# A change to a kernel

A Trainium2 kernel in raw Bass. Each change is traced through the code before it is run; then its result is given, and at the end why.

## The inputs

From the reference program:

~~~python
D_MODEL = 1024
BATCH = 1
SEQ = 256
DEPTH = 1
CHUNK = 64
EPS = 1e-6
N_BRANCH = 2
CONV_DIM = D_MODEL
CONV_WIDTH = 3
SSM_EXPAND = 2
D_SSM = SSM_EXPAND * D_MODEL
SSM_HEAD_DIM = 64
SSM_HEADS = D_SSM // SSM_HEAD_DIM
SSM_GROUPS = 8
SSM_STATE = 128
SSM_CONV_WIDTH = 4
SSM_CONV_DIM = D_SSM + 2 * SSM_GROUPS * SSM_STATE
DT_MIN = 1e-3
DT_MAX = 1e-1
D_FF = 4 * D_MODEL
N_MOD = 6
HEAD_DIM = 64
FOX_HEADS = 8
DIFF_HEADS = 4
FOX_WIDTH = FOX_HEADS * HEAD_DIM
DIFF_WIDTH = DIFF_HEADS * 2 * HEAD_DIM
MIX_WIDTH = FOX_WIDTH + DIFF_WIDTH
IN_WIDTH = 3 * FOX_WIDTH + FOX_HEADS + 3 * DIFF_WIDTH
D_FF_2 = ((8 * D_MODEL // 3 + 255) // 256) * 256
BLOCK_Q = 128
_drawn_inputs = setup_inputs
def setup_inputs(seed=0):
    out = dict(first_inputs(seed))
    for name, value in second_inputs(seed + 1).items():
        if name != "x":
            out[name + "_2"] = value
    return out
def setup_inputs(seed=0):
    import zlib
    import numpy as np
    out = dict(_drawn_inputs(seed))
    spreads = {}
    factors = {'ssm_conv_b': 8.0,
     'd_skip': 7.037,
     'ssm_norm_w': 3.275,
     'ln1_g_2': 8.0,
     'ln2_g_2': 8.0,
     'b_f_2': 8.0,
     'fox_qk_g_2': 8.0,
     'diff_qk_g_2': 8.0,
     'diff_lam_2': 3.197,
     'diff_norm_g_2': 26.428}
    for name, (base, spread) in spreads.items():
        noise = np.random.default_rng([zlib.crc32(name.encode()), seed]).standard_normal(out[name].shape)
        drawn = base * np.exp(spread * noise) if base else spread * noise
        out[name] = __import__('jax').numpy.asarray(drawn.astype(out[name].dtype))
    for name, factor in factors.items():
        out[name] = (out[name] * factor).astype(out[name].dtype)
    return out
~~~

## The kernel

This version passes the check below. Parts that the changes do not touch are left out, as marked.

~~~python
from contextlib import ExitStack
import numpy as np
import concourse.bass as bass
from concourse import mybir
F32 = mybir.dt.float32
F32R = mybir.dt.float32r
I32 = mybir.dt.int32
ALU = mybir.AluOpType
ACT = mybir.ActivationFunctionType
AX_X = mybir.AxisListType.X
P = 128
T = 256
TT = T // P
D = 1024
KB = D // P
CW = 256
NB = CW // P
DSSM = 2 * D
HEADS = 32
GROUPS = 8
HD = 64
DFF1 = 4 * D
# ... lines 23 to 26 left out
NRAW, NHL, NACC, NF = 3, 3, 3, 4
STAGGER = 448
C2_GAP = 4
NA0 = 2 * D // CW
U1, YC, YS, MG, U2, HID, U3, MX, U4, HID2 = 0, 8, 16, 32, 40, 48, 80, 88, 96, 104
class Step:
    def __init__(self, kind, j, part, kts, cols, act, kt0=0, k=0, nk=1):
        self.kind, self.j, self.part, self.kts, self.cols = kind, j, part, kts, cols
# ... lines 35 to 40 left out
        self.full = kts * cols == KB * CW
        self.tile = None
def plan():
    steps = []
    def add(kind, j, w, r0, rows, c0, cols, act, kt0=0, k=0, nk=1):
        steps.append(Step(kind, j, (w, r0, rows, c0, cols), rows // P, cols, act, kt0, k, nk))
    w_in = "w_in"
    GL, CB, CC, CX, Z, XBC = 0, 2 * D, 3 * D, 4 * D, 5 * D, 5 * D + DSSM
    DT = XBC + DSSM + 2 * GROUPS * P
    add("dt", 0, w_in, 0, D, DT, HEADS, U1)
    for j in range(16):
        add("xbc", j, w_in, 0, D, XBC + (2 * j + 16) % 32 * P, CW, U1)
    for j in range(4):
        add("cc", j, w_in, 0, D, CC + j * CW, CW, U1)
        add("cx", j, w_in, 0, D, CX + j * CW, CW, U1)
        add("cb", j, w_in, 0, D, CB + j * CW, CW, U1)
    def gated_conv(j):
        add("gc", j, w_in, 0, D, GL + j * CW, CW, U1)
        add("co", j, "w_conv_out", 0, D, j * CW, CW, YC)
    for j in range(2):
        gated_conv(j)
    for j in range(8):
        add("z", j, w_in, 0, D, Z + j * CW, CW, U1)
    for j in range(2, 4):
        gated_conv(j)
    for j in range(4):
        add("gs", j, w_in, 0, D, GL + D + j * CW, CW, U1)
        for k in range(2):
            add("so", j, "w_ssm_out", k * D, D, j * CW, CW, YS, k * KB, k, 2)
    for j in range(4):
        add("wo", j, "w_o", 0, D, j * CW, CW, MG)
    for j in range(DFF1 // CW):
        add("up", j, "w_up", 0, D, j * CW, CW, U2)
    for j in range(4):
        for k in range(4):
            add("dn", j, "w_down", k * D, D, j * CW, CW, HID, k * KB, k, 4)
    w2 = "w_in_2"
    for kind, j, c0 in (("dq", 0, 1544), ("dk", 0, 2056), ("dv", 0, 2568), ("fg", 0, 1536),
                        ("dq", 1, 1800), ("dk", 1, 2312), ("dv", 1, 2824),
                        ("fq", 0, 0), ("fk", 0, 512), ("fq", 1, 256), ("fk", 1, 768), ("fv", 0, 1024), ("fv", 1, 1280)):
        add(kind, j, w2, 0, D, c0, 8 if kind == "fg" else CW, U3)
    for j in range(4):
        add("o2", j, "w_out_2", 0, D, j * CW, CW, MX)
    for j in range(DFF2 // CW):
        add("gt", j, "w_gate_2", 0, D, j * CW, CW, U4)
        add("u2", j, "w_up_2", 0, D, j * CW, CW, U4)
    for j in range(4):
        for k, rows in enumerate((D, D, DFF2 - 2 * D)):
            add("d2", j, "w_down_2", k * D, rows, j * CW, CW, HID2, k * KB, k, 3)
    g = 0
    for s in steps:
# ... lines 92 to 97 left out
    for n, s in enumerate(steps):
        if s.kind in ("dt", "up", "dq", "gt") and s.j == 0:
            s.group = 3 if s.kind == "dt" else 2
            for m in range(1, s.group):
                steps[n + m].group = 0
    turn = 0
    spare = {}
    for n, s in enumerate(steps):
        if s.k:
            s.banks = steps[n - 1].banks
            continue
        s.banks = []
        for nb in range(NB):
# ... lines 111 to 116 left out
        if s.group == 3:
            spare[n + 1], spare[n + 2] = [None, "M0"], ["M1", "M2"]
# ... lines 119 to 121 left out
    for s in steps:
        s.tile = counts[s.full]
        counts[s.full] += 1
    return steps
def tile_rows(w, part, kts):
    name, r0, rows, c0, cols = part
    return w[name][0][r0:r0 + rows, c0:c0 + cols].reshape(kts, P, cols).transpose(1, 0, 2).reshape(P, kts * cols)
N_VEC = 3 * HEADS + 8 + 4 * HD
def param_rows(w):
    rows = np.zeros((3, P, P), np.float32)
    at = 0
    for name in ("ln1", "ln2", "b_ada", "b_ada_2"):
        v = w[name].reshape(-1, P)
# ... lines 135 to 137 left out
    for name in ("conv_w", "ssm_norm_w", "final_norm", "ln1_g_2", "ln2_g_2", "ssm_conv_b"):
        v = w[name].reshape(-1, P)
# ... lines 140 to 142 left out
        v = w[name][0]
        rows[1, at:at + 2, 0:HD] = v
        rows[1, at:at + 2, HD:P] = v
        at += 2
    rows[1, at:at + 1] = w["diff_norm_g_2"]
# ... lines 148 to 154 stand in the diff
    first = {}
    for n, s in enumerate(steps):
        first.setdefault((s.kind, s.j, s.k), n)
    start_of = {}
    for n, s in enumerate(steps):
        start_of.setdefault(s.kind, n)
    QK_ORDER = [(s.kind, s.j) for s in steps if s.kind in ("dq", "dk", "fq", "fk")]
# ... lines 162 to 164 left out
    NCOL = 12 * KB - NB * NA0
    C2COL = 48 - NB * NA0
# ... lines 167 to 171 left out
    def col_ready(c):
        return col_step[c - NB * NA0 - 1] + 2
# ... lines 174 to 180 left out
    stream = [("ada", 0), ("ada", 1), ("ada", 2), ("step", 0), ("step", 1), ("ada", 3), ("ada", 4), ("step", 2)]\
        + [("ada", n) for n in range(5, NA0)]
    for n in range(3, NS):
# ... lines 184 to 186 left out
    with ExitStack() as ctx, ExitStack() as programs:
        def sb(name, shape, dt=F32, stack=ctx):
            return stack.enter_context(nc.sbuf_tensor(name, shape, dt))
# ... lines 190 to 195 left out
        S = Sems()
        raw = sb("raw", [P, NRAW, KB, CW])
        w_hi = sb("w_hi", [P, NHL, KB, CW], F32R)
        w_lo = sb("w_lo", [P, NHL, KB, CW], F32R)
# ... lines 200 to 202 left out
        arena = ExitStack()
        xs = sb("xs", [P, 16, T], F32, arena)
        bct = sb("bct", [P, 16, T], F32, arena)
        xdt = sb("xdt", [P, TT, DSSM], F32, arena)
        ych = sb("ych", [P, KB, T], F32R, arena)
        ycl = sb("ycl", [P, KB, T], F32R, arena)
        mc = sb("mc", [P, KB, T], F32, arena)
        arena.close()
        arena = ExitStack()
        sb("skip_xs", [P, 16, T], F32, arena)
        ysh = sb("ysh", [P, 16, T], F32R, arena)
        ysl = sb("ysl", [P, 16, T], F32R, arena)
        arena.close()
        arena = ExitStack()
        hidh = sb("hidh", [P, 32, T], F32R, arena)
        hidl = sb("hidl", [P, 32, T], F32R, arena)
        arena.close()
        arena = ExitStack()
        qk = sb("qk", [P, 16, T], F32, arena)
        v = sb("v", [P, TT, D], F32, arena)
        mxh = sb("mxh", [P, KB, T], F32R, arena)
        mxl = sb("mxl", [P, KB, T], F32R, arena)
# ... lines 225 to 234 stand in the diff
        gain = sb("gain", [P, 5, KB])
        small = sb("small", [P, 16])
        ident = sb("ident", [P, P])
        ones = sb("ones", [P, P])
        blk64 = sb("blk64", [P, P])
# ... lines 240 to 258 left out
        arena = ExitStack()
        cum_t = sb("cum_t", [P, 3 * P], F32R, arena)
        arena.close()
        maps = sb("maps", [P, 3 * 2 * 3 * P])
        seg, ex, sc = (maps[:, i * 6 * P:(i + 1) * 6 * P].rearrange("p (a b) -> p a b", b=3 * P) for i in range(3))
        colw = sb("colw", [P, 2, D])
# ... lines 265 to 275 left out
        dt_sb = sb("dt_sb", [P, TT, HEADS])
        dta = sb("dta", [P, TT, 2 * HEADS])
        nac = sb("nac", [P, TT, HEADS])
        hb = par_all[:, 3 * P:3 * P + 3 * HEADS].rearrange("p (a b) -> p a b", b=HEADS)
# ... lines 280 to 285 stand in the diff
        acc = [ctx.enter_context(nc.psum_tensor(f"acc{i}", [P, 512], F32)) for i in range(NACC)]
        M0, M1, M2, M3, M4 = (ctx.enter_context(nc.psum_tensor(f"m{i}", [P, 512], F32)) for i in range(5))
        BANK = {f"acc{i}": b for i, b in enumerate(acc)} | {"M0": M0, "M1": M1, "M2": M2}
        ln_cols, ada_b = par[:, 0, 0:16], par[:, 0, 16:112]
# ... lines 290 to 292 left out
        SH = [mod[:, 0:8], mod[:, 24:32], None, mod[:, 48:56], mod[:, 72:80]]
        SCL = [mod[:, 8:16], mod[:, 32:40], None, mod[:, 56:64], mod[:, 80:88]]
        GATE = [mod[:, 16:24], mod[:, 40:48], mod[:, 64:72], mod[:, 88:96]]
# ... lines 296 to 298 left out
        def dest(i):
            for base, hi, lo, n0 in ((HID2, hidh, hidl, 0), (U4, uh, ul, 0), (MX, mxh, mxl, None), (U3, uh, ul, 0),
                                     (HID, hidh, hidl, 0), (U2, uh, ul, 0), (MG, ych, ycl, 0), (YS, ysh, ysl, 0),
                                     (YC, ych, ycl, 0), (U1, uh, ul, 0)):
                if i >= base:
                    b = i - base
                    if n0 is None:
                        b = (b + 4) % 8
                    return hi[:, b, :], lo[:, b, :]
        def operands(base):
# ... lines 309 to 318 stand in the diff
                return "qk_raw", NB * QK_ORDER.index((s.kind, s.j)) + nb + 1
            return {
                "dt": ("dt_z", nb + 1), "fg": ("fg_z", nb + 1), "xbc": ("conv_done", i + 1), "cc": ("cc_out", i + 1),
                "cx": ("cx_in", i + 1), "cb": ("f_ready", YC + i + 1), "gc": ("gate", i + 1), "gs": ("gate", 9 + i),
# ... lines 323 to 346 left out
        def split_late(n):
            return I0 <= n < start_of["o2"]
# ... lines 349 to 351 left out
        for s_ in steps:
            unfinished.append(unfinished[-1] + (not s_.last))
        def wait_step(eng, n):
            if steps[n].last:
                eng.wait_ge(S("acc_ready"), steps[n].g + NB)
            else:
                eng.wait_ge(S("part_done"), unfinished[n + 1])
        block = programs.enter_context(nc.Block())
        @block.sync
# ... lines 361 to 366 stand in the diff
                    if n == C2COL:
                        sp.wait_ge(S("col_sum"), n)
                        sp.dma_start(cact[:, :], a["c_rows"][1:2, :].to_broadcast([P, D])).then_inc(S("c2_in"), 16)
                    if n >= 2:
                        sp.wait_ge(S("col_sum"), n - 1)
                    sp.dma_start(colw[:, n % 2, :], a["ada_cols"][n]).then_inc(S(f"col_in{n % 2}"), 16)
                    continue
# ... lines 374 to 387 stand in the diff
            sp.wait_ge(S("out_done"), 16 * KB)
        @block.gpsimd
        def _(pool):
            pool.memset(ident[:, :], 0.0).then_inc(S("pc"), 1)
            pool.memset(ones[:, :], 1.0).then_inc(S("pc"), 1)
            pool.memset(blk64[:, :], 0.0).then_inc(S("pc"), 1)
            pool.memset(tri[:, :], 1.0).then_inc(S("pc"), 1)
            pool.memset(mask_st[:, :], 0.0).then_inc(S("pc"), 1)
            pool.memset(mask_ts[:, :], 0.0).then_inc(S("pc"), 1)
            pool.memset(eps[:, 0:1], EPS).then_inc(S("pc"), 1)
            pool.memset(stg[:, :, 0:3], 0.0).then_inc(S("pc"), 1)
            distf = ex[:, 0, :]
            disti = ex[:, 1, :].bitcast(I32)
            pool.iota(disti[:, 0:P], pattern=[[1, P]], base=0, channel_multiplier=-1).then_inc(S("pc"), 1)
            pool.iota(disti[:, P:3 * P], pattern=[[1, T]], base=-P, channel_multiplier=-1).then_inc(S("pc"), 1)
            pool.wait_ge(S("pc"), 10)
            pool.affine_select(out=ident[:, :], in_=ident[:, :], compare_op=ALU.not_equal, fill=1.0, base=0,
                               pattern=[[-1, P]], channel_multiplier=1).then_inc(S("pc"), 1)
            for i, o in enumerate((0, HD)):
                pool.wait_ge(S("pc"), 11 + i)
                pool.memset(blk64[o:o + HD, o:o + HD], 1.0).then_inc(S("pc"), 1)
            pool.wait_ge(S("pc"), 13)
            pool.affine_select(out=tri[:, :], in_=tri[:, :], compare_op=ALU.is_ge, fill=0.0, base=0,
                               pattern=[[1, T]], channel_multiplier=-1).then_inc(S("pc"), 1)
            pool.affine_select(out=mask_st[:, :], in_=mask_st[:, :], compare_op=ALU.is_ge, fill=NEG, base=0,
                               pattern=[[1, P]], channel_multiplier=-1).then_inc(S("pc"), 1)
            pool.tensor_copy(distf, disti).then_inc(S("pc"), 1)
            pool.wait_ge(S("pc"), 16)
            for dst, src in ((mask_ts, mask_ts[:, :]), (dist_ts, distf)):
                pool.affine_select(out=dst[:, 0:P], in_=src[:, 0:P], compare_op=ALU.is_ge, fill=NEG, base=0,
                                   pattern=[[-1, P]], channel_multiplier=1).then_inc(S("pc"), 1)
                pool.affine_select(out=dst[:, P:3 * P], in_=src[:, P:3 * P], compare_op=ALU.is_ge, fill=NEG, base=P,
                                   pattern=[[-1, T]], channel_multiplier=1).then_inc(S("pc"), 1)
            pool.memset(eps[:, 1:2], EPS * EPS).then_inc(S("pc"), 1)
            pool.tensor_copy(mask_r[:, :], mask_st[:, :]).then_inc(S("pc"), 1)
            pool.tensor_copy(ident_r[:, :], ident[:, :]).then_inc(S("pc"), 1)
            pool.memset(eps_ones[:, :], EPS).then_inc(S("pc"), 1)
            pool.wait_ge(S("pc"), 24)
            none = ident[2 * HEADS:P, 0:1]
            pool.tensor_copy(pick[2 * HEADS:P, :], none.to_broadcast([P - 2 * HEADS, HEADS])).then_inc(S("pc"), 1)
            pool.wait_ge(S("pc"), 25)
            pool.tensor_copy(cum_t[2 * HEADS:P, :], none.to_broadcast([P - 2 * HEADS, 3 * P])).then_inc(S("pc"), 1)
            for i, o in enumerate((0, HEADS)):
                pool.wait_ge(S("pc"), 26 + i)
                pool.tensor_copy(pick[o:o + HEADS, :], ident[o:o + HEADS, o:o + HEADS]).then_inc(S("pc"), 1)
            pool.wait_ge(S("pc"), N_CONST)
# ... lines 434 to 445 left out
            def lo_part(i):
                hi, lo = dest(i)
                pool.wait_ge(S("act_hi"), i + 1)
                pool.tensor_tensor(lo, fr[:, i % NF, :], hi.bitcast(F32), ALU.subtract).then_inc(S("act_lo"), 1)
# ... lines 450 to 467 left out
            for n in range(NS):
                s = steps[n]
# ... lines 470 to 511 left out
                if s.kind == "u2":
                    for nb in range(NB):
                        lo_part(HID2 + NB * s.j + nb)
        @block.scalar
        def _(act):
# ... lines 517 to 525 stand in the diff
                x = fr[:, i % NF, :]
                act.wait_ge(S("f_ready"), i + 1)
                if shift is None:
                    act.activation(hi, x, ACT.Copy).then_inc(S("act_hi"), 1)
                else:
                    act.activation(hi, x, ACT.Identity, bias=shift)
                    act.activation(x, x, ACT.Identity, bias=shift).then_inc(S("act_hi"), 1)
            def x_square(n, b):
                if n == 0:
                    act.wait_ge(S("x_in"), 16)
                else:
                    act.wait_ge(S("x_ready"), KB * (n - 1) + b + 1)
                for x in range(2 if n == 2 else 1):
# ... lines 539 to 542 left out
                    if x:
                        ins = act.activation(sq[:, k % 4, :], xT[:, b, :], ACT.Square, scale=final_w[:, b:b + 1])
                    else:
                        ins = act.activation(sq[:, k % 4, :], xT[:, b, :], ACT.Square)
# ... lines 547 to 549 left out
            def inverse_root(dst, sums, n, done):
                link(act.activation(dst, sums, ACT.Ln, bias=eps[:, 0:1], scale=1.0 / n))
                act.activation(dst, dst, ACT.Exp, scale=-0.5).then_inc(S(done), 1)
            def x_root(n):
                act.wait_ge(S("xsum_done"), SUMS[n])
                if n == 2:
                    link(act.activation(M3[:, 0:T], M3[:, T:2 * T], ACT.Ln, bias=eps[:, 1:2], scale=1.0 / D))
                    act.activation(M3[:, 0:T], M3[:, 0:T], ACT.Exp, scale=-0.5).then_inc(S("xroot"), 1)
                    inverse_root(sq[:, 0, :], M4[:, 0:T], D, "xroot")
                else:
                    inverse_root(M3[:, 0:T], M4[:, 0:T], D, "xroot")
# ... lines 561 to 568 left out
                ins.then_inc(S("act_chain"), 1)
                act.wait_ge(S("act_chain"), chain[0])
            def log1p_exp_parts(w, z, k):
                act.wait_ge(S(("dt_z", "fg_z")[k]), NB)
                link(act.activation(w[:, 0, :], z, ACT.Abs))
# ... lines 574 to 584 stand in the diff
            x_root(0)
            act.activation(nega[:, :], hb[:, 1, :], ACT.Exp).then_inc(S("nega"), 1)
            act.wait_ge(S("lam_dots"), 1)
# ... lines 588 to 597 stand in the diff
                    b, e = m % 2, EX[m % 4]
                    act.wait_ge(S("mx_done"), m + 1)
                    if m >= 4:
                        act.wait_ge(S("tr_done"), product_with(m - 4) + 1)
                    act.activation(e[:, 0:P], seg[:, b, 0:P], ACT.Exp, bias=nmx[:, b, 0:1],
                                   accum_out=rs[:, m % 4, 0:1])
                    act.activation(e[:, P:3 * P], seg[:, b, P:3 * P], ACT.Exp, bias=nmx[:, b, 1:2],
                                   accum_out=rs[:, m % 4, 1:2]).then_inc(S("ex_done"), 1)
                c = product_of(m - 2)
                if c is not None:
# ... lines 608 to 610 left out
                    act.activation(sc[:, c % 2, :], M3[:, 0:3 * P], ACT.Copy).then_inc(S("pt_done"), 1)
# ... lines 612 to 622 left out
                    hi_part(MX + 4 + (c - 4) // 2)
                c = product_of(m - 6)
                if c is not None and c < 4:
                    hi_part(MX + c)
            jq = 0
# ... lines 628 to 634 stand in the diff
                if n == C2_AT:
                    act.wait_ge(S("c2_in"), 16)
                    act.activation(cact[:, :], cact[:, :], ACT.Silu).then_inc(S("cact"), 1)
                zs = n - Z0
                if 1 <= zs < 9:
# ... lines 640 to 651 left out
                for nb in range(NB):
# ... lines 653 to 660 left out
                    if s.kind == "xbc":
# ... lines 662 to 665 left out
                        act.activation(cv[:, i % 2, :], ps, ACT.Identity, bias=ssm_b[:, fb:fb + 1],
                                       scale=ssm_w[:, 96 + fb:97 + fb]).then_inc(S("cv_init"), 1)
                    if s.kind == "cc":
                        if s.j:
                            act.wait_ge(S("cx_in"), NB * (s.j - 1) + nb + 1)
                        act.activation(cct[:, nb, :], ps, ACT.Copy).then_inc(free, 1)
# ... lines 672 to 678 left out
                    if s.kind == "z":
# ... lines 680 to 684 left out
                        act.activation(gt[:, nb, :], ps, ACT.Silu).then_inc(free, 1)
# ... lines 686 to 690 left out
                    if s.kind == "gt":
# ... lines 692 to 694 left out
                        act.activation(gt[:, nb, :], ps, ACT.Silu).then_inc(free, 1)
                    if s.kind in ("dq", "dk", "fq", "fk"):
# ... lines 697 to 700 left out
                        act.activation(qk[:, b, :], ps, ACT.Copy).then_inc(free, 1)
                    if s.kind in ("fv", "dv"):
                        o = (4 * (s.kind == "dv")) * P + s.j * CW
                        act.activation(v[:, nb, o:o + CW], ps, ACT.Copy).then_inc(free, 1)
                    prev = steps[n - 1].kind if n else ""
                    if nb == 0 and prev in ("dq", "dk", "fq", "fk"):
# ... lines 707 to 710 left out
                        act.activation(qs[:, :], M0[:, 0:8], ACT.Copy).then_inc(S("qsum_read"), 1)
                        act.wait_ge(S("qsum_read"), jq)
                        inverse_root(qr[:, :], qs[:, :], HD, "qroot")
                    if X0 <= n and NB * (n - X0) + nb - 1 in range(32):
# ... lines 715 to 718 left out
                        act.activation(dst, cv[:, i % 2, :], ACT.Silu).then_inc(S("silu_done"), 1)
# ... lines 720 to 728 left out
                    if 0 <= q < HEADS:
                        if q % 4 == 0:
                            g = q // 4
                            act.wait_ge(S("scores"), g + 1)
                            if g == 0:
                                act.wait_ge(S("pc"), N_CONST)
                            if g >= 2:
                                act.wait_ge(S("mul_done"), 4 * (g - 1))
                            act.activation(sc[:, g % 2, :], M3[:, 0:3 * P], ACT.Copy).then_inc(S("sc_done"), 1)
# ... lines 738 to 742 left out
                        bank = (M1, M2)[q % 2]
                        act.activation(EXS[q % 4][:, 0:T], bank[:, 0:T], ACT.Exp, bias=nac[:, 0, q:q + 1])
                        act.activation(EXS[q % 4][:, T:T + P], bank[:, T:T + P], ACT.Exp, bias=nac[:, 1, q:q + 1])\
                           .then_inc(S("exp_done"), 1)
                    if (n, nb) in tick_at:
# ... lines 748 to 753 stand in the diff
                if n == SOFT_AT:
                    log1p_exp_parts(dtr[:, 1:6, :], dtr[:, 0, :], 0)
                if s.kind == "fg":
                    log1p_exp_parts(dtr[:, 1:6, 0:16], dtr[:, 0, 0:16], 1)
                for b in z_blocks(zs):
# ... lines 759 to 766 left out
                if s.kind == "o2" and s.j == 3:
                    x_norm(4)
        @block.tensor
        def _(pe):
            free = {}
# ... lines 772 to 778 stand in the diff
                if n == 0:
                    for i in range(KB):
                        pe.wait_ge(S("xsq"), i + 1)
                        pe.matmul(M4[:, 0:T], ones[:, :], sq[:, i % 4, :], start=(i == 0), stop=(i == KB - 1))\
                          .then_inc(S("xsum_done"), 1)
                else:
                    last = sq[:, square_at(n, KB - 1) % 4, :]
                    pe.wait_ge(S("sq_added"), added_at(n, KB - 2) + 1)
                    pe.matmul(M4[:, 0:T], ones[:, :], rt[:, 0, :], start=True, stop=False)
                    if n == 2:
                        last_w = sq[:, square_at(n, KB - 1, 1) % 4, :]
                        pe.wait_ge(S("sq_added"), added_at(n, KB - 2, 1) + 1)
                        pe.matmul(M3[:, T:2 * T], ones[:, :], rt[:, 1, :], start=True, stop=False)
# ... lines 792 to 794 left out
                        pe.matmul(M4[:, 0:T], ones[:, :], last, start=False, stop=True)
                        pe.wait_ge(S("xsq"), square_at(n, KB - 1, 1) + 1)
                        pe.matmul(M3[:, T:2 * T], ones[:, :], last_w, start=False, stop=True).then_inc(S("xsum_done"), 1)
                    else:
                        pe.wait_ge(S("xsq"), square_at(n, KB - 1) + 1)
                        pe.matmul(M4[:, 0:T], ones[:, :], last, start=False, stop=True).then_inc(S("xsum_done"), 1)
                free["M4"] = ("xroot", ROOT[n] + (n == 2))
                free["M3"] = ("f_ready", NORM_U[3 if n == 2 else n] + KB)
# ... lines 803 to 810 stand in the diff
                out_ = BANK[s.banks[nb]]
                if nb == 0 and i == 0:
                    pe.wait_ge(S("lo_ready"), n + 1)
                if s.k == 0 and i == 0:
                    take(s.banks[nb])
                    free[s.banks[nb]] = drained(s, nb)
                kt = (4, 5, 6, 7, 0, 1, 2, 3)[i] if s.act == MX else i
                need = s.act + s.kt0 + i + 1
                if need > seen[0]:
# ... lines 820 to 826 stand in the diff
                    pairs = ((x_hi, wh), (x_hi, wl), (x_lo, wh))
                else:
                    o = out_[:, 0:T]
                    wh, wl = wh[:, nb * P:(nb + 1) * P], wl[:, nb * P:(nb + 1) * P]
                    pairs = ((wh, x_hi), (wh, x_lo), (wl, x_hi))
                for j, (l, r) in enumerate(pairs):
                    ins = pe.matmul(o, l, r, start=(s.k == 0 and i == 0 and not j),
                                    stop=(s.last and i == s.kts - 1 and j == 2))
                if i == s.kts - 1:
# ... lines 836 to 839 left out
            def products(n, nb):
                size = steps[n].group
                if size == 1:
                    for i in range(steps[n].kts):
                        product_part(n, nb, i)
                if size > 1 and nb == 0:
                    early = 4 if size == 3 else 0
                    order = [(m, b, i) for i in range(early) for m in range(n, n + 2) for b in range(NB)]
# ... lines 848 to 853 stand in the diff
                if q % 4 == 0 and q < HEADS:
                    g = q // 4
                    if g == 0:
                        pe.wait_ge(S("silu_done"), 32)
# ... lines 858 to 862 left out
                if q < HEADS:
                    bank = (M1, M2)[q % 2]
# ... lines 865 to 874 left out
                if 0 <= h < HEADS and h % 2:
                    pe.wait_ge(S("mul_done"), h + 1)
                    take("M4")
                    pair = ((h - 1, 0), (h, HD))
                    for w, o in pair:
                        pe.matmul(M4[o:o + HD, 0:T], xdt[:, 0, w * HD:(w + 1) * HD], EXS[w % 4][:, 0:T], start=True,
                                  stop=False)
                    for w, o in pair:
                        pe.matmul(M4[o:o + HD, P:T], xdt[:, 1, w * HD:(w + 1) * HD], EXS[w % 4][:, T:T + P], start=False,
                                  stop=True).then_inc(S("y_done"), 1)
                    free["M4"] = ("yadd_done", h // 2 + 1)
            def x_transpose(i):
                bank = ("M3", "M4")[i % 2]
                pe.wait_ge(S("silu_done"), 16 + i + 1)
                take(bank)
                b = (M3, M4)[i % 2]
# ... lines 891 to 894 left out
            def z_spread(g):
                take("M4")
                pe.wait_ge(S("zroot"), g // 4 + 1)
                for t in range(TT):
                    ins = pe.matmul(M4[:, t * P:(t + 1) * P], zr[:, g, t:t + 1].to_broadcast([P, P]), ident[:, :], start=True, stop=True)
                ins.then_inc(S("zbc_done"), 1)
                free["M4"] = ("f_ready", YS + NB * (g + 1))
            def attn_tick(m):
                if m < 16:
                    bank = (M1, M2)[m % 2]
# ... lines 905 to 937 left out
                if c is not None:
# ... lines 939 to 945 left out
                    if c < 4 or c % 2 == 0:
                        take("M4")
                    pe.matmul(M4[o:o + n_, 0:T], v[:, 0, lo_:lo_ + n_], pt[:, 0:T], start=True, stop=False)
                    pe.matmul(M4[o:o + n_, P:T], v[:, 1, lo_:lo_ + n_], pt[:, T:T + P], start=False, stop=True)\
                      .then_inc(S("pv_done"), 1)
                    if c < 4:
                        free["M4"] = ("o_copied", c + 1)
                    elif c % 2:
                        free["M4"] = ("f_ready", MX + 4 + (c - 4) // 2 + 1)
                c = product_of(m - 5)
                if c is not None and c < 4:
                    pe.wait_ge(S("osq"), c + 1)
                    take("M0")
                    pe.matmul(M0[:, 0:T], ones[:, :], sq[:, 0, :], start=True, stop=True).then_inc(S("osum"), 1)
                    free["M0"] = ("oroot", c + 1)
            jq = 0
            for n in range(NS):
                s = steps[n]
                for nb in range(NB):
                    products(n, nb)
                    if n == SOFT_AT + 2 and nb == 0:
                        pe.wait_ge(S("dta_done"), 1)
                        take("M3")
                        for t in range(TT):
                            o = M3[:, t * HEADS:(t + 1) * HEADS]
                            if t:
                                pe.matmul(o, ones[:, :], dta[:, 0, 0:HEADS], start=True, stop=False)
# ... lines 973 to 985 left out
                    if nb == 0 and n and steps[n - 1].kind in ("dq", "dk", "fq", "fk"):
# ... lines 987 to 996 left out
                    if nb == 1 and n and steps[n - 1].kind in ("dq", "dk", "fq", "fk"):
# ... lines 998 to 1009 left out
                    if s.kind == "fq" and s.j == 0 and nb == 1:
                        pe.wait_ge(S("nlf_done"), 1)
                        take("M0")
                        for t in range(TT):
                            o = M0[:, t * 8:(t + 1) * 8]
                            if t:
                                pe.matmul(o, ones[:, :], nlf[:, 0, :], start=True, stop=False)
# ... lines 1017 to 1020 left out
                if 1 <= zs < 9:
# ... lines 1022 to 1024 left out
                    for t in range(TT):
                        c = TT * (zs - 1) + t
                        for i in range(NB):
                            ins = pe.matmul(M3[:, c:c + 1], sq[:, 2 * (zs % 2) + i, t * P:(t + 1) * P], ones[:, 0:1],
# ... lines 1029 to 1031 left out
                if s.kind == "wo" and s.j == 3:
                    x_sum(1)
                    keep_busy(7)
                if s.kind == "dn" and s.j == 3 and s.last:
                    x_sum(2)
                    keep_busy(7)
# ... lines 1038 to 1040 left out
                if s.kind == "o2" and s.j == 3:
                    x_sum(4)
                    keep_busy(7)
        @block.vector
        def _(dve):
            chain = [0]
            def link(ins):
                chain[0] += 1
                ins.then_inc(S("dve_chain"), 1)
                dve.wait_ge(S("dve_chain"), chain[0])
# ... lines 1051 to 1057 stand in the diff
                    dve.wait_ge(S("act_lo"), i - NF + 1)
                return fr[:, i % NF, :]
            def make_gain(n):
                link(dve.scalar_tensor_tensor(gain[:, n, :], SCL[n], 1.0, LN[n], ALU.add, ALU.mult))
            def x_norm(n):
                dve.wait_ge(S("xroot"), ROOT[n])
                m = 3 if n == 2 else n
                for b in range(KB):
                    i = NORM_U[m] + b
                    f = f_slot(i)
                    ins = dve.scalar_tensor_tensor(f, xT[:, b, :], gain[:, m, b:b + 1], M3[:, 0:T], ALU.mult, ALU.mult)
# ... lines 1069 to 1072 left out
            def final_norm():
                dve.wait_ge(S("xroot"), ROOT[2] + 1)
                for b in range(KB):
                    dve.scalar_tensor_tensor(xT[:, b, :], xT[:, b, :], final_w[:, b:b + 1], sq[:, 0, :], ALU.mult,
# ... lines 1077 to 1085 left out
                dve.wait_ge(S("sp_ln"), k + 1)
                link(dve.tensor_tensor(w[:, 4, :], w[:, 4, :], w[:, 3, :], ALU.add))
                link(dve.tensor_scalar(w[:, 0, :], z, sign, 0.0, ALU.mult, ALU.max))
                link(dve.tensor_tensor(w[:, 4, :], w[:, 4, :], w[:, 0, :], ALU.add))
            def early_ada(n):
# ... lines 1091 to 1101 stand in the diff
            def early_u(n):
                if n == 0:
# ... lines 1104 to 1110 stand in the diff
            dve.tensor_reduce(small[:, 2:3], lamw[:, 0, :], AX_X, ALU.add)
            dve.tensor_reduce(small[:, 3:4], lamw[:, 2, :], AX_X, ALU.add).then_inc(S("lam_dots"), 1)
            link(dve.tensor_scalar(small[:, 6:7], qk_gain[:, 0:1], HD ** -0.5, None, ALU.mult))
            link(dve.tensor_scalar(small[:, 7:8], qk_gain[:, 2:3], HD ** -0.5, None, ALU.mult))
# ... lines 1115 to 1127 stand in the diff
            early_u(4)
            split_lo(2)
# ... lines 1130 to 1140 stand in the diff
                    dve.wait_ge(S("y_done"), 2 * p + 2)
                    dve.scalar_tensor_tensor(xs[:, p, :], xs[:, p, :], dsk[:, p:p + 1], M4[:, 0:T], ALU.mult,
                                             ALU.add).then_inc(S("yadd_done"), 1)
            def attn_tick(m):
                c = product_of(m - 6)
# ... lines 1146 to 1160 left out
                if m < 16:
                    b = m % 2
                    bank = (M1, M2)[b]
# ... lines 1164 to 1177 left out
                if c is not None and c < 4:
                    dve.wait_ge(S("pv_done"), c + 1)
                    dve.tensor_copy(cv[:, c % 2, :], M4[:, 0:T]).then_inc(S("o_copied"), 1)
                if c is not None and c >= 4 and c % 2:
                    dve.wait_ge(S("pv_done"), c + 1)
                    dve.tensor_copy(f_slot(MX + 4 + (c - 4) // 2), M4[:, 0:T]).then_inc(S("f_ready"), 1)
# ... lines 1184 to 1187 left out
            for n in range(NS):
                s = steps[n]
                if 3 <= n + 2 < NS and not split_late(n) and s.kind != "xbc":
                    split_lo(n + 2)
                if n == MOD1_AT:
                    dve.wait_ge(S("col_sum"), 40 - NB * NA0)
                    make_gain(1)
                if n == MOD2_AT:
                    dve.wait_ge(S("col_sum"), 48 - NB * NA0)
                if s.kind == "o2" and s.j == 0:
                    dve.wait_ge(S("col_sum"), 72 - NB * NA0)
                if s.kind == "d2" and s.j == 0 and s.k == 0:
                    dve.wait_ge(S("col_sum"), NCOL)
                for nb in range(NB):
# ... lines 1202 to 1211 left out
                    if s.kind == "xbc":
# ... lines 1213 to 1215 left out
                        for tap in (2, 1, 0):
                            o = 3 - tap
                            ins = dve.scalar_tensor_tensor(cv[:, i % 2, o:T], ps[:, 0:T - o],
                                                           ssm_w[:, 32 * tap + fb:32 * tap + fb + 1], cv[:, i % 2, o:T],
                                                           ALU.mult, ALU.add)
# ... lines 1221 to 1228 stand in the diff
                        dve.wait_ge(S("xs_t"), i + 1)
                        dve.tensor_tensor(xdt[:, :, i * P:(i + 1) * P].rearrange("p t (h d) -> p t h d", d=HD),
                                          (M3, M4)[i % 2][:, 0:T].rearrange("p (t h d) -> p t h d", t=TT, d=HD),
                                          dt_sb[:, :, 2 * i:2 * i + 2].unsqueeze(3).to_broadcast([P, TT, 2, HD]),
                                          ALU.mult).then_inc(S("xdt_done"), 1)
# ... lines 1234 to 1264 left out
                    for kind, gate in (("wo", 0), ("dn", 1), ("o2", 2), ("d2", 3)):
                        if s.kind == kind and s.last:
                            ready()
                            b = NB * s.j + nb
                            dve.scalar_tensor_tensor(xT[:, b, :], ps, GATE[gate][:, b:b + 1], xT[:, b, :], ALU.mult,
# ... lines 1270 to 1282 left out
                    prev = steps[n - 1] if n else None
# ... lines 1284 to 1306 left out
                    if split_late(n) and nb == LO_NB:
                        split_lo(n + 2)
# ... lines 1309 to 1329 left out
                for b in z_blocks(zs):
                    g = b // NB
                    dve.wait_ge(S("zbc_done"), g + 1)
                    dve.scalar_tensor_tensor(f_slot(YS + b), xs[:, b, :], norm_w[:, b:b + 1], M4[:, 0:T], ALU.mult,
                                             ALU.mult).then_inc(S("f_ready"), 1)
                for m in col_at.get(n - 1, ()):
                    c = NB * NA0 + m
                    if c == 48:
                        dve.wait_ge(S("cact"), 2)
                    dve.wait_ge(S(f"col_in{m % 2}"), 16 * (m // 2 + 1))
                    w = colw[:, m % 2, :]
                    dve.tensor_tensor_reduce(w, w, cact[:, :], 1.0, ada_b[:, c:c + 1], ALU.mult, ALU.add,
                                             mod[:, c:c + 1]).then_inc(S("col_sum"), 1)
                if s.kind == "wo" and s.j == 3:
                    x_norm(1)
                if s.kind == "dn" and s.j == 3 and s.last:
                    dve.wait_ge(S("col_sum"), 64 - NB * NA0)
# ... lines 1347 to 1353 left out
                if s.kind == "o2" and s.j == 3:
                    dve.wait_ge(S("col_sum"), 88 - NB * NA0)
                    make_gain(4)
                    x_norm(4)
def kernel(**inputs):
    import numpy as _np
# ... lines 1360 to 1363 left out
    w = {name: _np.asarray(x) for name, x in inputs.items()}
    steps = plan()
    ada = _np.concatenate([w["w_ada"][0].T, w["w_ada_2"][0].T], axis=0).reshape(12 * KB, P, D)
    laid = {
# ... lines 1368 to 1374 stand in the diff
    for s in steps:
        if not s.full:
            laid[f"rest{s.tile}"] = tile_rows(w, s.part, s.kts)
    arrays, args = {}, {}
    for name, x in laid.items():
        x = _np.ascontiguousarray(x)
# ... lines 1381 to 1385 left out
    return r.results[0]["out"].reshape(P, KB, T).transpose(2, 1, 0).reshape(1, T, D)
~~~

## The check

Each version is built for the chip and then run in the instruction-level simulator with its race detector on. The run must end, and the outputs must be finite and agree with the reference within bounds. A version can fail by a data race, a semaphore race, a deadlock, NaN or inf, wrong values, a read of memory that it has not written, or a refusal by the build. The simulator fills memory that was never written with NaN and refuses most reads of bytes that still belong to an earlier tile.

## Change 1, to the kernel above

~~~diff
--- before.py
+++ after.py
@@ -148,7 +148,8 @@
     rows[2] = w["ssm_conv_w"].reshape(P, P)
     cols = rows.transpose(2, 0, 1).reshape(P, 3 * P)
     vec = np.concatenate([w[name].reshape(-1) for name in ("dt_bias", "a_log", "d_skip", "b_f_2", "diff_lam_2")])
-    return np.concatenate([cols, np.broadcast_to(vec, (P, N_VEC))], axis=1)
+    c_col = w["c"].reshape(KB, P).T
+    return np.concatenate([cols, np.broadcast_to(vec, (P, N_VEC)), c_col], axis=1)
 def build(nc, a, out):
     steps = plan()
     NS = len(steps)
@@ -225,10 +226,13 @@
         arena.close()
         arena = ExitStack()
         ada_w = sb("ada_w", [P, NA0, NB, D], F32, arena)
+        dt_raw = sb("dt_raw", [P, KB, HEADS], F32, arena)
+        dt_hi = sb("dt_hi", [P, KB, HEADS], F32R, arena)
+        dt_lo = sb("dt_lo", [P, KB, HEADS], F32R, arena)
         arena.close()
         sb("arena", [P, 18, D])
         xT = sb("xT", [P, KB, T])
-        par_all = sb("par_all", [P, 3 * P + N_VEC])
+        par_all = sb("par_all", [P, 3 * P + N_VEC + KB])
         par = par_all[:, 0:3 * P].rearrange("p (a b) -> p a b", b=P)
         cact = sb("cact", [P, D])
         mod = sb("mod", [P, 96])
@@ -280,6 +284,7 @@
         nega = sb("nega", [P, HEADS])
         dsk = sb("dsk", [P, HEADS // 2])
         bf = par_all[:, 3 * P + 3 * HEADS:3 * P + 3 * HEADS + 8]
+        c_col = par_all[:, 3 * P + N_VEC:3 * P + N_VEC + KB]
         lamw = par_all[:, 3 * P + 3 * HEADS + 8:3 * P + N_VEC].rearrange("p (a b) -> p a b", b=HD)
         nlf = sb("nlf", [P, TT, 8])
         fcum = sb("fcum", [P, TT, 8])
@@ -309,10 +314,19 @@
             return {U1: (uh, ul), YC: (ych, ycl), YS: (ysh, ysl), MG: (ych, ycl), U2: (uh, ul), HID: (hidh, hidl),
                     U3: (uh, ul), MX: (mxh, mxl), U4: (uh, ul), HID2: (hidh, hidl)}[base]
         def raw_of(n):
-            return raw[:, n % NRAW, 0:steps[n].kts, 0:steps[n].cols]
+            if n == 0:
+                return dt_raw[:, :, :]
+            return raw[:, (n - 1) % NRAW, 0:steps[n].kts, 0:steps[n].cols]
+        def weights(n):
+            if n == 0:
+                return dt_hi[:, :, :], dt_lo[:, :, :]
+            return tuple(w[:, (n - 1) % NHL, 0:steps[n].kts, 0:steps[n].cols] for w in (w_hi, w_lo))
+        def raw_name(n):
+            return f"raw_in{(n - 1) % NRAW}" if n else "dt_in"
         def wait_raw(eng, n):
-            eng.wait_ge(S(f"raw_in{n % NRAW}"), 16 * (n // NRAW + 1))
+            eng.wait_ge(S(raw_name(n)), 16 * ((n - 1) // NRAW + 1) if n else 16)
         N_CONST = 28
+        N_FIRST = 7
         def drained(s, nb):
             i = NB * s.j + nb
             if s.kind in ("dq", "dk", "fq", "fk"):
@@ -361,6 +375,7 @@
         def _(sp):
             sp.dma_start(cact[:, :], a["c_rows"][0:1, :].to_broadcast([P, D])).then_inc(S("c_in"), 16)
             sp.dma_start(par_all[:, :], a["params"]).then_inc(S("par_in"), 16)
+            sp.dma_start(xT[:, :, :], a["x"].rearrange("p (k t) -> p k t", t=T)).then_inc(S("x_in"), 16)
             for item in stream:
                 kind, n = item
                 if kind == "col":
@@ -374,14 +389,12 @@
                 if kind == "ada":
                     sp.dma_start(ada_w[:, n, :, :], a["ada_tiles"][n].rearrange("p (b k) -> p b k", k=D))\
                       .then_inc(S(f"ada_in{n}"), 16)
-                    if n == 0:
-                        sp.dma_start(xT[:, :, :], a["x"].rearrange("p (k t) -> p k t", t=T)).then_inc(S("x_in"), 16)
                     continue
-                if n >= NRAW:
+                if n > NRAW:
                     sp.wait_ge(S("lo_ready"), n - NRAW + 1)
                 s = steps[n]
                 src = a["tiles"][s.tile] if s.full else a[f"rest{s.tile}"]
-                sp.dma_start(raw_of(n), src.rearrange("p (k c) -> p k c", c=s.cols)).then_inc(S(f"raw_in{n % NRAW}"), 16)
+                sp.dma_start(raw_of(n), src.rearrange("p (k c) -> p k c", c=s.cols)).then_inc(S(raw_name(n)), 16)
             for b in range(KB):
                 sp.wait_ge(S("x_ready"), 4 * KB + b + 1)
                 sp.dma_start(out[:, b * T:(b + 1) * T], xT[:, b, :]).then_inc(S("out_done"), 16)
@@ -517,9 +530,9 @@
             def split_hi(n):
                 s = steps[n]
                 wait_raw(act, n)
-                if n >= NHL:
+                if n > NHL:
                     wait_step(act, n - NHL)
-                act.activation(w_hi[:, n % NHL, 0:s.kts, 0:s.cols], raw_of(n), ACT.Copy)\
+                act.activation(weights(n)[0], raw_of(n), ACT.Copy)\
                    .then_inc(S("hi_ready"), 1)
             def hi_part(i, shift=None):
                 hi, _ = dest(i)
@@ -574,11 +587,12 @@
                 act.activation(w[:, 1, :], w[:, 0, :], ACT.Exp, scale=-1.0).then_inc(S("sp_e"), 1)
                 act.wait_ge(S("sp_w"), k + 1)
                 act.activation(w[:, 3, :], w[:, 2, :], ACT.Ln).then_inc(S("sp_ln"), 1)
-            act.wait_ge(S("pc"), N_CONST)
+            act.wait_ge(S("pc"), N_FIRST)
             act.activation(small[:, 9:10], eps[:, 0:1], ACT.Silu)
             act.wait_ge(S("par_in"), 16)
             act.wait_ge(S("c_in"), 16)
             act.activation(cact[:, :], cact[:, :], ACT.Silu).then_inc(S("cact"), 1)
+            act.activation(c_col, c_col, ACT.Silu).then_inc(S("c_col"), 1)
             log_exp_table()
             for i in range(KB):
                 x_square(0, i)
@@ -588,10 +602,14 @@
             act.activation(small[:, 4:6], small[:, 2:4], ACT.Exp).then_inc(S("lam_exp"), 1)
             split_hi(0)
             for b in range(KB):
-                if b == 1:
+                act.wait_ge(S("shift_sum"), b + 1)
+                act.activation(mod[:, b:b + 1], M4[:, T + b:T + b + 1], ACT.Identity, bias=ada_b[:, b:b + 1])\
+                   .then_inc(S("shift_read"), 1)
+                if b == 2:
                     split_hi(1)
-                if b == 3:
+                if b == 4:
                     split_hi(2)
+                act.wait_ge(S("shift_read"), b + 1)
                 hi_part(U1 + b, SH[0][:, b:b + 1])
             def attn_tick(m):
                 if m < 16:
@@ -628,7 +646,7 @@
             pending = []
             for n in range(NS):
                 s = steps[n]
-                if 3 <= n + 2 < NS and not split_late(n):
+                if 3 <= n + 2 < NS and not split_late(n) and n != 2:
                     split_hi(n + 2)
                 if (s.kind, s.j) in (("wo", 3), ("dn", 3), ("o2", 3)) and s.last:
                     log_exp_table()
@@ -748,6 +766,8 @@
                         attn_tick(tick_at[n, nb])
                     if split_late(n) and nb == 0:
                         split_hi(n + 2)
+                    if n == 1 and nb == 0:
+                        split_hi(4)
                     if n == SOFT_AT + 2 and nb == 0:
                         act.wait_ge(S("ac_done"), 1)
                         act.activation(cum_t[0:2 * HEADS, 0:T], M3[0:2 * HEADS, T:2 * T], ACT.Copy).then_inc(S("cum_hi"), 1)
@@ -772,7 +792,16 @@
             def take(bank):
                 if bank in free:
                     pe.wait_ge(S(free[bank][0]), free[bank][1])
-            pe.wait_ge(S("pc"), N_CONST)
+            def shift(n):
+                pe.wait_ge(S(f"ada_in{n}"), 16)
+                if n == 0:
+                    pe.wait_ge(S("c_col"), 1)
+                else:
+                    pe.wait_ge(S("shift_read"), n)
+                for kt in range(KB):
+                    ins = pe.matmul(M4[:, T + n:T + n + 1], ada_w[:, n, 0, kt * P:(kt + 1) * P], c_col[:, kt:kt + 1],
+                                    start=(kt == 0), stop=(kt == KB - 1))
+                ins.then_inc(S("shift_sum"), 1)
             def x_sum(n):
                 take("M4")
                 take("M3")
@@ -803,8 +832,13 @@
             def keep_busy(count):
                 for _ in range(count):
                     pe.matmul(M1[:, 0:T], ones[:, :], tri[:, :], start=True, stop=True)
+            pe.wait_ge(S("pc"), N_FIRST)
+            for _ in range(12):
+                pe.matmul(M1[:, 0:P], ones[:, :], ones[:, :], start=True, stop=True)
             x_sum(0)
-            keep_busy(7)
+            pe.wait_ge(S("xroot"), 1)
+            shift(0)
+            pe.wait_ge(S("pc"), N_CONST)
             def product_part(n, nb, i):
                 s = steps[n]
                 H, L = operands(s.act)
@@ -820,7 +854,7 @@
                     pe.wait_ge(S("act_lo"), need)
                     seen[0] = need
                 x_hi, x_lo = H[:, s.kt0 + kt, :], L[:, s.kt0 + kt, :]
-                wh, wl = w_hi[:, n % NHL, kt, 0:s.cols], w_lo[:, n % NHL, kt, 0:s.cols]
+                wh, wl = (w[:, kt, :] for w in weights(n))
                 if s.tokens_out:
                     o = out_[:, 0:s.cols]
                     x_hi, x_lo = x_hi[:, nb * P:(nb + 1) * P], x_lo[:, nb * P:(nb + 1) * P]
@@ -848,6 +882,8 @@
                     order += [(n + 2, b, i) for i in range(early) for b in range(NB)]
                     order += [(m, b, i) for i in range(early, KB) for m in range(n, n + size) for b in range(NB)]
                     for m, b, i in order:
+                        if size == 3 and m == b == 0 and i + 1 < KB:
+                            shift(i + 1)
                         product_part(m, b, i)
             seen = [0]
             def scan_slot(q):
@@ -1051,7 +1087,7 @@
             def split_lo(n):
                 s = steps[n]
                 dve.wait_ge(S("hi_ready"), n + 1)
-                hi, lo = (w[:, n % NHL, 0:s.kts, 0:s.cols] for w in (w_hi, w_lo))
+                hi, lo = weights(n)
                 dve.tensor_tensor(lo, raw_of(n), hi.bitcast(F32), ALU.subtract).then_inc(S("lo_ready"), 1)
             def f_slot(i):
                 if i >= NF:
@@ -1091,11 +1127,9 @@
                 dve.wait_ge(S(f"ada_in{n}"), 16)
                 if n == 0:
                     dve.wait_ge(S("cact"), 1)
-                for b in range(NB):
-                    w, c = ada_w[:, n, b, :], n + KB * b
-                    ins = dve.tensor_tensor_reduce(w, w, cact[:, :], 1.0, ada_b[:, c:c + 1], ALU.mult, ALU.add,
-                                                   mod[:, c:c + 1])
-                ins.then_inc(S("ada_sum"), 1)
+                w, c = ada_w[:, n, 1, :], n + KB
+                dve.tensor_tensor_reduce(w, w, cact[:, :], 1.0, ada_b[:, c:c + 1], ALU.mult, ALU.add,
+                                         mod[:, c:c + 1]).then_inc(S("ada_sum"), 1)
                 dve.wait_ge(S("ada_sum"), n + 1)
                 link(dve.scalar_tensor_tensor(gain[:, 0, n:n + 1], SCL[0][:, n:n + 1], 1.0, LN[0][:, n:n + 1], ALU.add,
                                               ALU.mult))
@@ -1104,7 +1138,6 @@
                     dve.wait_ge(S("xroot"), 1)
                 dve.scalar_tensor_tensor(f_slot(U1 + n), xT[:, n, :], gain[:, 0, n:n + 1], M3[:, 0:T], ALU.mult,
                                          ALU.mult).then_inc(S("f_ready"), 1)
-            dve.wait_ge(S("pc"), N_CONST)
             dve.wait_ge(S("par_in"), 16)
             link(dve.tensor_tensor(lamw[:, 0, :], lamw[:, 0, :], lamw[:, 1, :], ALU.mult))
             link(dve.tensor_tensor(lamw[:, 2, :], lamw[:, 2, :], lamw[:, 3, :], ALU.mult))
@@ -1115,13 +1148,14 @@
             link(dve.tensor_scalar(small[:, 8:9], dn_gain, 1.0 - LAM_INIT, None, ALU.mult))
             for half in range(2):
                 link(dve.tensor_copy(dsk[half * HD:(half + 1) * HD, :], hb[half * HD:(half + 1) * HD, 2, half:HEADS:2]))
-            for n in range(3):
-                early_ada(n)
+            early_ada(0)
+            early_ada(1)
             early_u(0)
+            early_u(1)
+            early_ada(2)
             split_lo(0)
-            early_u(1)
+            early_u(2)
             split_lo(1)
-            early_u(2)
             early_ada(3)
             early_u(3)
             early_ada(4)
@@ -1130,11 +1164,13 @@
             for n in range(5, NA0):
                 early_ada(n)
                 early_u(n)
+            dve.wait_ge(S("pc"), N_CONST)
             dve.wait_ge(S("lam_exp"), 1)
             link(dve.tensor_tensor(small[:, 1:2], small[:, 5:6], small[:, 4:5], ALU.subtract))
             link(dve.tensor_scalar(small[:, 0:1], small[:, 1:2], -LAM_INIT, None, ALU.add))
             dve.wait_ge(S("nega"), 1)
             link(dve.tensor_scalar(nega[:, :], nega[:, :], -1.0, None, ALU.mult))
+            split_lo(3)
             def yadd_slot(q):
                 if q >= 3 and q % 2:
                     p = (q - 3) // 2
@@ -1221,8 +1257,8 @@
                             if tap:
                                 link(ins)
                         ins.then_inc(free, 1)
-                        if nb == 0:
-                            split_lo(n + 2)
+                        if nb == 0 and n != 2:
+                            split_lo(4 if n == 1 else n + 2)
                     slot = NB * (n - X0) + nb
                     if 18 <= slot < 34:
                         i = slot - 18
@@ -1368,7 +1404,8 @@
         "params": param_rows(w),
         "x": w["x"][0].T.reshape(KB, P, T).transpose(1, 0, 2).reshape(P, KB * T),
         "c_rows": _np.concatenate([w["c"], w["c_2"]], axis=0),
-        "ada_tiles": ada[0:NB * NA0].reshape(NB, NA0, P, D).transpose(1, 2, 0, 3).reshape(NA0, P, NB * D),
+        "ada_tiles": _np.concatenate([w["w_ada"][0][:, 0:D].reshape(KB, P, NA0, P).transpose(2, 1, 0, 3).reshape(NA0, P, D),
+                                      ada[NA0:NB * NA0]], axis=2),
         "ada_cols": ada[NB * NA0:12 * KB],
         "tiles": _np.stack([tile_rows(w, s.part, s.kts) for s in steps if s.full]),
     }
~~~

### Trace

1. The diff, hunk by hunk.
 - `param_rows`: appends `c_col`, KB=8 columns, to the params.
 - Arena: `dt_raw`, `dt_hi`, `dt_lo` placed behind `ada_w`; `par_all` grows by 8 columns.
 - `c_col` view of `par_all`.
 - `raw_of`, `weights`, `raw_name`, `wait_raw`: step 0 gets its own buffers and semaphore `dt_in`; the rings index by n-1. `N_FIRST = 7`.
 - sync: the `x` load moves ahead; the ring wait becomes `n > NRAW`.
 - ACT: `split_hi` uses `weights(n)`; the initial wait is `pc` 7; Silu of `c_col`; the shift columns are read from M4[:, T+b]; `split_hi(1)` and `split_hi(2)` move to b==2 and b==4; `split_hi(4)` moves into step 1.
 - PE: `shift(n)` into M4, semaphores `shift_sum`, `shift_read`; warm-up on M1; `shift(i + 1)` inside the step 0 order.
 - DVE: `split_lo` uses `weights(n)`; `early_ada` reduces only the scale half; early order changed; `N_CONST` wait moved; `split_lo(3)` added, `split_lo(4)` in step 1.
 - Host: `ada_tiles` repacked.

2. Space and overlap. NA0 = 2048/256 = 8, so `ada_w` takes 8*2*1024*4 = 65536 B. The three dt buffers take 8*32*4 = 1024 B each, ending at 68608. `arena` holds 18*4096 = 73728 B. The dt bytes overlap `mc`, which starts at 65536. `mc` belongs to the gated convolution, whose steps come after dt and the 16 xbc steps, so its bytes are needed only after the dt products. `par_all` grows by 32 B. This closes.

3. Layout of the shift matmul. The host takes `w_ada[0][:, 0:D].reshape(KB, P, NA0, P).transpose(2, 1, 0, 3)`, giving [n, p, kt, q]. PE reads `ada_w[:, n, 0, kt * P:(kt + 1) * P]` as stationary and `c_col[:, kt:kt + 1]` as moving. `c_col` is `w["c"].reshape(KB, P).T`, so c_col[p, kt] = c[kt*128+p]. The sum over p and kt is shift output n*128+q. The second half is `ada[NA0:NB*NA0]`, blocks 8..15, which `early_ada` reads as `ada_w[:, n, 1, :]` with c = n+8. ACT adds `ada_b[:, b:b + 1]`. The values agree. `early_ada` writes back only half 1, so PE's half 0 stays intact.

4. `N_FIRST`. The first seven `pc` increments are ident, ones, blk64, tri, mask_st, mask_ts, eps[:,0:1]. PE uses `ones`, ACT uses `eps[:, 0:1]`; both are among the seven, and neither is rewritten later in the printed Pool code. Could memset 8 complete before memset 7? The Trainium skill's GPSIMD page has each core take its share in order, with completion needing all eight cores, so the seventh completes first. The DVE lines before the moved wait read params, `ada_w`, `cact`, `mod`, `gain`, xT, M3 and split buffers, none of them Pool constants.

5. M4 as a shared bank. `x_sum(0)` writes M4[:, 0:T]; ACT reads it and raises `xroot`; PE has `pe.wait_ge(S("xroot"), 1)` before `shift(0)`. `shift(n)` for n>0 waits `shift_read` n, so ACT has read column n-1 before PE writes the bank again. ACT reads only after `shift_sum` b+1. The start flag clears bits across the bank, by the Trainium skill's PSUM page, yet no other group is open there. The next printed user is `x_transpose`, behind `silu_done` 17, beyond ACT's own wait on `shift_read` 8. No collision.

6. Rings. Steps 1, 2, 3 take raw slots 0, 1, 2; step 4 takes slot 0 after `lo_ready` 4-3+1 = 2, meaning step 1 has been split. `wait_raw` for n=4 is 16*(3//3+1) = 32 on `raw_in0`, the second load. `split_hi(4)` waits for step 1, `split_hi(3)` for nothing, its slot being fresh. These counts are consistent.

7. Do the startup waits make progress? ACT runs `split_hi(0)`, then per b:
 `act.wait_ge(S("shift_sum"), b + 1)`, the M4 read, then `if b == 2: split_hi(1)`, then `hi_part`.
 So hi_ready 1 exists before the loop, and hi_ready 2 comes only after `shift_sum` 3.
 PE does `shift(0)` (shift_sum 1), waits `pc` 28, and enters `products(0, 0)`. The dt step has `s.group = 3`, so early = 4 and the order is `for i in range(early) for m in range(n, n + 2) for b in range(NB)`: (0,0,0), (0,1,0), (1,0,0), (1,1,0), (0,0,1), and so on.
 - (0,0,0): `shift(1)`, shift_sum 2, needs ada_in1 and shift_read 1, which ACT gives at b=0. Then `product_part(0,0,0)` waits lo_ready 1 and act_lo 1.
 - (0,1,0): no new blocker.
 - (1,0,0): `if nb == 0 and i == 0: pe.wait_ge(S("lo_ready"), n + 1)` with n=1 asks lo_ready 2.
 - (0,0,1): only here comes `shift(2)`, the source of shift_sum 3.

8. Who gives lo_ready 2? DVE runs early_ada(0), early_ada(1), early_u(0), early_u(1), early_ada(2), split_lo(0) (lo_ready 1), early_u(2), then split_lo(1). That last one starts with `dve.wait_ge(S("hi_ready"), n + 1)`, here 2. hi_ready 2 is `split_hi(1)` on ACT. Could ACT have reached it? At b=0 it consumes shift_sum 1, at b=1 shift_sum 2 and f_ready 2, then stands at b=2 on shift_sum 3. PE stands at (1,0,0) on lo_ready 2 with `shift(2)` still behind that wait.

9. Could another source break the ring? Printed increments of `shift_sum` are only `shift`, of `hi_ready` only `split_hi`, of `lo_ready` only `split_lo`. PE's instructions are in program order, since only weight loads can be pulled ahead, and the wait on ACT sits in its own stream before the split. In the old code `split_hi(1)` at b==1 depended on no PE sum, so there was no such ring. The cycle closes: PE(lo_ready 2) → DVE(hi_ready 2) → ACT(shift_sum 3) → PE. It holds on any timing of DMAs.

10. Remaining place: `split_hi(2)` at b==4 waits shift_sum 5, from `shift(4)` at (0,0,3). Step 2's first product comes after the early loop over steps 0 and 1, so that placement alone would not block. Only the placement at b==2 is too late.

11. Weighing. Layout, arena space, M4 sharing and ring counts close. The one fault found is certain on every schedule and lies before the first product of step 1. The forecast is a deadlock at startup among PE, DVE and ACT.

Verdict before the run: it deadlocks (chance of passing: 3 in 100).

### Result

The version deadlocked.

~~~text
DeadlockException: Deadlock detected!
simulate(): machine quiescent with 33 timeline(s) still parked — deadlock:
  core 0 I-11130: parked on SemWait { wait: SyncWait { sync_type: semaphore, id: 144, ant_name: Some("hi_ready"), wait_mode: sem_ge_imm, wait_value: Some(2), wait_reg: None }, receive_overhead_ns: 7 }
  core 0 I-1154: parked on SemWait { wait: SyncWait { sync_type: semaphore, id: 145, ant_name: Some("shift_sum"), wait_mode: sem_ge_imm, wait_value: Some(3), wait_reg: None }, receive_overhead_ns: 8 }
[cut]
~~~

## Trying a fix

Steps 7 to 9 found this ring. The message's hi_ready 2 is DVE's wait in split_lo(1), its shift_sum 3 is ACT's at b == 2; the cut part would hold PE's lo_ready 2. A repair must put split_hi(1) ahead of the shift_sum 3 wait.

~~~diff
--- before.py
+++ after.py
@@ -606,5 +606,5 @@
                 act.activation(mod[:, b:b + 1], M4[:, T + b:T + b + 1], ACT.Identity, bias=ada_b[:, b:b + 1])\
                    .then_inc(S("shift_read"), 1)
-                if b == 2:
+                if b == 1:
                     split_hi(1)
                 if b == 4:
~~~

At b == 1 ACT has needed only shift_sum 2, which shift(1) gives before (1,0,0). Then hi_ready 2 leads to lo_ready 2, and shift(2) follows. split_hi(2) needs shift_sum 5, given at (0,0,3), ahead of step 2's products. split_lo(3) now stands before DVE's main loop and needs ACT to pass step 0, where left-out lines might hide a second ring. That and the untested layout are the remaining risks. Chance of passing: 83 in 100.

The patched version passed the check.

The pass confirms that the startup ring is gone; the patched version was not run on a chip. The patch cures the fault. "A repair must put split_hi(1) ahead" is too strong: issuing `shift(2)` ahead of PE's wait on `lo_ready` 2 is another place to mend. Given up is the change's later turn for `split_hi(1)`, which again stands before `hi_part(U1 + 1, ...)`. The forecast's second ring in left-out lines was a guess; none showed.

## Why change 1 failed

The deciding rule comes from the code: a wait in an engine's stream holds everything issued after it, so a wait placed ahead of a producer becomes a condition of that producer. Before the change no `shift_sum` wait stood in the loop, and `split_hi(1)` needed there only its own weight load and `f_ready` 1, which DVE gave before its own `split_lo(0)`.

A chip would hang too, since the semaphore waits themselves cannot be met, a cause the Trainium skill's page on debugging hangs names; not run there.

The trace in hindsight. The forecast before the run was right. Steps 7 and 8 decided it, and they hold.

Step 9 is false in "depended on no PE sum": before its `split_hi(1)` the old stream also ran `x_root(0)`, which waits `xsum_done`. The true fact is that it needed no sum issued after PE's `lo_ready` 2 wait.

Step 10 holds, and the patched version keeps `split_hi(2)` at b == 4. The space and ring counts recount correctly. In step 5 the figure `silu_done` 17 belongs to `x_transpose(0)`, which takes M3; the first transpose into M4 is `x_transpose(1)`, behind `silu_done` 18, and this leaves the step's conclusion unchanged. Step 2's use of `mc` and step 5's next user of M4 lean on left-out lines; the deadlock tests neither, though the patched version keeps them and passes.

To carry over. When a cross-engine wait comes to stand ahead of a producer in one stream, because either of them is new or was moved, write out by hand the issue order of the engine that gives the awaited increment. Check that no wait ahead of that increment needs, directly or through other engines, what the held producer gives.
